# A change to a kernel

A Trainium2 kernel in raw Bass. Each change is traced through the code before it is run; then its result is given, and at the end why.

## The inputs

From the reference program:

~~~python
D_MODEL = 1024
BATCH = 1
SEQ = 512
DEPTH = 2
DEC_BATCH = 8
DEC_SEQ = 8
PAST_LEN = 512
PAGE_SIZE = 128
HEAD_DIM = 64
N_ATTN_HEADS = 8
D_ATTN = N_ATTN_HEADS * HEAD_DIM
D_CONV = D_MODEL - D_ATTN
D_MIX = D_ATTN + D_CONV
D_IN = 3 * D_ATTN + 2 * D_CONV
CONV_WIDTH = 31
CONV_HIST = CONV_WIDTH - 1
DIL_PAIRS = ((128, 1), (512, 4), (2048, 16))
WINDOW_MAX = max(w for w, _ in DIL_PAIRS)
QBLOCK = 128
ROT_DIM = HEAD_DIM // 4
ROPE_THETA = 500000.0
D_FF = -(-8 * D_MODEL // (3 * 256)) * 256
DN_ALPHA = (2 * DEPTH) ** 0.25
DN_BETA = (8 * DEPTH) ** -0.25
LN_EPS = 1e-5
NEG_INF = -1e30
kernel_name = 'hymba_dilated_conformer_decoder_step'
_drawn_inputs = setup_inputs
def setup_inputs(seed: int = 0) -> dict:
    key = jax.random.key(seed)
    ks = jax.random.split(key, 26)
    f32 = jnp.float32
    def nrm(k, shape, scale):
        return jax.random.normal(k, shape, f32) * scale
    buf = min(WINDOW_MAX, PAST_LEN)
    col_scale = jnp.ones((D_IN,), f32).at[2 * D_ATTN:3 * D_ATTN].set(DN_BETA)
    return {
        'x_prompt': nrm(ks[0], (BATCH, SEQ, D_MODEL), 1.0),
        'x_sample': nrm(ks[1], (DEC_BATCH, DEC_SEQ, D_MODEL), 1.0),
        'cache_k': nrm(ks[2], (DEPTH, DEC_BATCH, buf, N_ATTN_HEADS, HEAD_DIM), 1.0),
        'cache_v': nrm(ks[3], (DEPTH, DEC_BATCH, buf, N_ATTN_HEADS, HEAD_DIM), 1.0),
        'state_conv': nrm(ks[4], (DEPTH, DEC_BATCH, CONV_HIST, D_CONV), 0.5),
        'c_prompt': nrm(ks[5], (BATCH, D_MODEL), 1.0),
        'c_sample': nrm(ks[6], (DEC_BATCH, D_MODEL), 1.0),
        'w_in': nrm(ks[7], (DEPTH, D_MODEL, D_IN), D_MODEL ** -0.5) * col_scale,
        'conv_w': nrm(ks[8], (DEPTH, CONV_WIDTH, D_CONV), CONV_WIDTH ** -0.5),
        'conv_b': nrm(ks[9], (DEPTH, D_CONV), 0.02),
        'conv_ln_g': 1.0 + nrm(ks[10], (DEPTH, D_CONV), 0.05),
        'conv_ln_b': nrm(ks[11], (DEPTH, D_CONV), 0.02),
        'beta_attn': 1.0 + nrm(ks[12], (DEPTH, D_ATTN), 0.05),
        'beta_conv': 1.0 + nrm(ks[13], (DEPTH, D_CONV), 0.05),
        'w_out': nrm(ks[14], (DEPTH, D_MIX, D_MODEL), D_MIX ** -0.5 * DN_BETA),
        'ln1_g': 1.0 + nrm(ks[15], (DEPTH, D_MODEL), 0.05),
        'ln1_b': nrm(ks[16], (DEPTH, D_MODEL), 0.02),
        'w_gate': nrm(ks[17], (DEPTH, D_MODEL, D_FF), D_MODEL ** -0.5),
        'w_up': nrm(ks[18], (DEPTH, D_MODEL, D_FF), D_MODEL ** -0.5),
        'w_down': nrm(ks[19], (DEPTH, D_FF, D_MODEL), D_FF ** -0.5 * DN_BETA),
        'ln2_g': 1.0 + nrm(ks[20], (DEPTH, D_MODEL), 0.05),
        'ln2_b': nrm(ks[21], (DEPTH, D_MODEL), 0.02),
        'w_ada': nrm(ks[22], (DEPTH, D_MODEL, 6 * D_MODEL), 0.5 * D_MODEL ** -0.5),
        'b_ada': nrm(ks[23], (DEPTH, 6 * D_MODEL), 0.02),
    }
def setup_inputs(seed=0):
    import zlib
    import numpy as np
    out = dict(_drawn_inputs(seed))
    spreads = {}
    factors = {'conv_b': 8.0, 'conv_ln_g': 8.0, 'conv_ln_b': 31.539, 'beta_attn': 8.0, 'beta_conv': 8.0}
    for name, (base, spread) in spreads.items():
        noise = np.random.default_rng([zlib.crc32(name.encode()), seed]).standard_normal(out[name].shape)
        drawn = base * np.exp(spread * noise) if base else spread * noise
        out[name] = jnp.asarray(drawn.astype(out[name].dtype))
    for name, factor in factors.items():
        out[name] = (out[name] * factor).astype(out[name].dtype)
    return out
~~~

## The kernel

This version passes the check below. Parts that the changes do not touch are left out, as marked.

~~~python
from contextlib import ExitStack
import numpy as np
import concourse.bass as bass
from concourse import mybir
F32 = mybir.dt.float32
F32R = mybir.dt.float32r
ACT = mybir.ActivationFunctionType
ALU = mybir.AluOpType
AX = mybir.AxisListType
P = 128
D = 1024
DEPTH = 2
SEQ = 512
NB, NT = 8, 8
NS = NB * NT
T = SEQ + NS
H = T // 2
HP_ = SEQ - H
KT = D // P
HD = 64
NH = 8
DA = NH * HD
CT = DA // P
FF = 2816
FT = FF // P
CW = 31
HIST = CW - 1
PAST = 512
NVEC = CT * CW + 5 * CT + 4 * KT
# ... lines 30 to 33 left out
HF = 3
LEAST = -3.0e38
M_ORDER = [*range(4, 8), *range(4)]
UNIT = KT * P
N_IN, N_OUT, N_GU = 2 * CT + 3 * CT, KT, 2 * FT
# ... lines 39 to 41 left out
OUT0 = IN0 + N_IN
GU0 = OUT0 + N_OUT
DN0 = GU0 + N_GU
UL = DN0 + N_DN
NC_ = NB + 1
V_EARLY = 2 * DEPTH
V_LATE = 4
A_UNITS, A_SLOTS = KT, 4
# ... lines 50 to 53 left out
ZL = Z_DN + KT // 2
V_CW = 0
V_CB = V_CW + CT * CW
V_CG = V_CB + CT
V_CLB = V_CG + CT
# ... lines 59 to 66 left out
QB = SEQ // P
E_OFF = [P * (q * (q + 1) // 2) for q in range(QB)]
E_ALL = P * QB * (QB + 1) // 2
PT_OFF = [0]
# ... lines 71 to 73 left out
SWAP = [i + 8 if i < 8 else i - 8 if i < 16 else i for i in range(32)]
KS = 5
PER = dict(lo_ready=UL, w_used=UL, hi_ready=UL, z_free=ZL, h_f=2 * KT, hs_f=2 * KT, h_hi=2 * KT, h_lo=2 * KT,
           rope_done=2 * CT, vt_ps=QB + 1, vnat_ready=QB + 1,
           q_zero=1, qk_staged=CT, v_staged=CT, s_ps=3 * NH, s_free=QB * NH, nm_ready=NH, exp_ready=QB * NH, p_ready=NH, pt_ps=QB * NH, pt_ready=QB * NH,
           o_ps=CT, o_free=CT, ss_ps=CT, ss_free=CT, nms_ready=CT, exps_ready=CT, ps_ready=CT, pts_ps=CT, pts_ready=2 * CT,
# ... lines 80 to 87 stand in the diff
    def of(self, ins):
        ins.then_inc(self.sem, 1)
        self.n += 1
        return self.n
    def wait(self, n):
        self.eng.wait_ge(self.sem, n)
    def link(self, ins):
        self.wait(self.of(ins))
    def restart(self):
        if self.n:
            self.wait(self.n)
            self.eng.sem_clear(self.sem)
            self.n = 0
def trunk(nc, xT, cT, ba_d, w_mod1, w_mod2, w_mix, w_dn, kc_d, vc_d, st_d, vec_d, rope_d, eye_d, mp_d, msc_d, msn_d,
          y_d, k_d, v_d, cp_d, cs_d):
    with ExitStack() as ctx:
        def sb(name, shape, dt=F32, where=ctx):
            return where.enter_context(nc.sbuf_tensor("sb_" + name, shape, dt))
        sems = {}
        for name in list(PER) + ["first_consts", "consts", "kc0", "kc1", "vc0", "vc1", "hist", "c_ready", "w_in0", "w_in1", "vec_in", "ada_used", "ada_sb", "ada_t", "ada_out", "mod_ready",
                                 "act_steps", "dve_steps", "pool_steps", "k_st", "v_st", "cv_st", "y_st", "carrier", "z_free1"]:
            sems[name] = ctx.enter_context(nc.semaphore(name))
        w_in = [sems["w_in0"], sems["w_in1"]]
        ada_in = [ctx.enter_context(nc.semaphore(f"ada_in{j}")) for j in range(A_SLOTS)]
        z_free = [sems["z_free"], sems["z_free1"]]
        kc_in = [sems["kc0"], sems["kc1"]]
        vc_in = [sems["vc0"], sems["vc1"]]
        def behind(eng, sem, value):
            eng.wait_ge(sem, value)
            eng.sem_inc(sems["carrier"], 1)
        def nth(l, name, k):
            return l * PER[name] + (k + 1 + FREE.get(name, 0))
# ... lines 120 to 140 left out
        vec = sb("vec", [P, NVEC])
# ... lines 142 to 153 left out
        h_lo = sb("h_lo", [P, KT, T], F32R)
        with ExitStack() as a:
# ... lines 156 to 158 left out
            with ExitStack() as b:
                sqc = sb("sqc", [P, CT, T], where=b)
# ... lines 161 to 170 left out
            with ExitStack() as b:
                E = sb("E", [P, 2, E_ALL], where=b)
                PT = sb("PT", [P, 2, E_ALL], where=b)
# ... lines 174 to 181 left out
                with ExitStack() as d:
                    sdc = sb("sdc", [P, T], where=d)
# ... lines 184 to 188 left out
            with ExitStack() as b:
                sqm = sb("sqm", [P, CT, T], where=b)
# ... lines 191 to 194 left out
        with ExitStack() as a:
            a_hi = sb("a_hi", [P, FT, T], F32R, where=a)
            a_lo = sb("a_lo", [P, FT, T], F32R, where=a)
            gate = sb("gate", [P, T], where=a)
            af = sb("af", [P, T], where=a)
        with ExitStack() as a:
# ... lines 201 to 203 left out
            rest2 = sb("rest2", [P, T], where=a)
            sd = sb("sd", [P, T], where=a)
            rstd = sb("rstd", [P, T], where=a)
            hf = sb("hf", [P, HF, T], where=a)
            acc_x = sb("acc_x", [P, T], where=a)
        SQ, MEAN, ACC = (sq_x, sq_h), (mean_x, mean_h), (acc_x, acc_h)
        KM = 6
        CENTRED = ((0, 3), (3, 6), (6, 7), (7, 8))
        ps = ctx.enter_context(nc.psum_tensor("ps", [P, 8, 512], F32))
        Z = [ps[:, 0:2, 0:H], ps[:, 2:4, 0:H]]
        CONV_STAT = ps[:, 0:2, 0:H]
        STAT = [ps[:, 4:6, 0:H], ps[:, 6:8, 0:H]]
        ada_w = [w_raw[:, 0], w_raw[:, 1], ada_ring[:, 0], ada_ring[:, 1]]
        def halves(t):
            return t.rearrange("p (h n) -> p h n", h=2)
        def by_seq(t):
            return t.rearrange("p (b t) -> p b t", b=NB)
        def ada_before(l):
            return l * V_LATE + V_EARLY
# ... lines 223 to 229 left out
        consts = [(x[:], xT), (rope[:], rope_d), (mp[:], mp_d), (msc[:], msc_d), (msn[:], msn_d)]
# ... lines 231 to 292 left out
        def _(pool):
            st = Steps(pool, s["pool_steps"])
            def modulate(l, q):
                for kt in range(KT):
                    hs, xs = by_seq(hf[:, kt % HF, SEQ:T]), by_seq(x[:, kt, SEQ:T])
                    pool.wait_ge(s["x_hat"], l * 2 * KT + (q * KT + kt + 1))
                    pool.wait_ge(s["h_lo"], l * 2 * KT + (q * KT + kt + 1))
                    st.link(nc.gpsimd.tensor_tensor(hs, xs, h_mul[:, kt, 1:].unsqueeze(2).to_broadcast([P, NB, NT]), ALU.mult))
                    nc.gpsimd.tensor_tensor(hs, hs, h_add[:, kt, 1:].unsqueeze(2).to_broadcast([P, NB, NT]), ALU.add)\
                        .then_inc(s["hs_f"], 1)
                st.restart()
# ... lines 304 to 335 left out
                    nc.gpsimd.tensor_copy(y[:, i, :], acc).then_inc(s["conv_done"], 1)
# ... lines 337 to 352 left out
                        nc.gpsimd.tensor_tensor(x[:, k], x[:, k], rest[:], ALU.subtract).then_inc(s["sub_pool"], 1)
# ... lines 354 to 356 left out
        def _(act):
            st = Steps(act, s["act_steps"])
            def split(l, base, i, n, u):
                j, seq, half = unit(l, base, i, n, u)
                act.wait_ge(w_in[j], half * 16 + 16)
                act.wait_ge(s["w_used"], seq + 1)
                nc.scalar.activation(w_hi[:, j, :], w_raw[:, j, :], ACT.Copy).then_inc(s["hi_ready"], 1)
            def computed(l, base, i, n, u):
                act.wait_ge(s["w_used"], unit(l, base, i, n, u)[1] + 3)
            def modulate(l, q):
                for kt in range(KT + 1):
                    if kt < KT:
                        act.wait_ge(s["x_hat"], l * 2 * KT + (q * KT + kt + 1))
                        act.wait_ge(s["h_lo"], l * 2 * KT + (q * KT + kt + 1))
                        nc.scalar.activation(hf[:, kt % HF, 0:SEQ], x[:, kt, 0:SEQ], ACT.Identity, scale=h_mul[:, kt, 0:1],
                                             bias=h_add[:, kt, 0:1]).then_inc(s["h_f"], 1)
                    if kt:
                        k = kt - 1
                        act.wait_ge(s["h_f"], nth(l, "h_f", q * KT + k))
                        act.wait_ge(s["hs_f"], nth(l, "hs_f", q * KT + k))
                        nc.scalar.activation(h_hi[:, k, :], hf[:, k % HF, :], ACT.Copy).then_inc(s["h_hi"], 1)
            def restore(kt, g, b):
                xt = x[:, bass.ds(kt, 1), :].rearrange("p o n -> p (o n)")
                nc.scalar.activation(xt, xt, ACT.Identity, scale=g[:, bass.ds(kt, 1)], bias=b[:, bass.ds(kt, 1)])\
                    .then_inc(s["ln_done"], 1)
            def gated(l, dst, u, m, g):
                scale = mod[:, bass.ds(m + g, 1), 0] if not isinstance(m, int) else mod[:, m + g, 0:1]
                nc.scalar.activation(dst[:, 0:H], Z[u][:, 0], ACT.Copy, scale=scale).then_inc(s["gm_act"], 1)
                nc.scalar.activation(dst[:, H:SEQ], Z[u][:, 1, 0:HP_], ACT.Copy, scale=scale).then_inc(s["gm_act"], 1)
            def squares(l, q, c):
# ... lines 387 to 398 stand in the diff
                nc.scalar.activation(halves(rest[:]), STAT[0], ACT.Copy, scale=1.0 / D).then_inc(s["ln_mean"], 1)
                act.wait_ge(s["ln_rest"], nth(l, "ln_rest", q))
                nc.scalar.activation(sd[:], rest2[:], ACT.Sqrt, bias=eps).then_inc(s["ln_sd"], 1)
            def ada_copy(v, g, bank):
                act.wait_ge(s["ada_used"], v * A_UNITS + (A_SLOTS + (g + 1) * A_UNITS // 2))
                act.wait_ge(s["ada_t"], v + 1)
                nc.scalar.activation(ada_o[:, g], ps[0:NC_, bank, :], ACT.Copy).then_inc(s["ada_sb"], 1)
            act.wait_ge(s["first_consts"], 16 * len(first_consts))
            nc.scalar.activation(c_in[:], c_in[:], ACT.Silu).then_inc(s["c_ready"], 1)
# ... lines 408 to 410 left out
            for dst, src in consts:
                act.dma_start(dst, src).then_inc(s["consts"], 16)
# ... lines 413 to 415 left out
            act.wait_ge(s["consts"], 16 * len(consts))
            with act.Fori(0, DEPTH) as l:
                act.wait_ge(s["ada_used"], ada_before(l) * A_UNITS + A_SLOTS)
# ... lines 419 to 446 left out
                def attend(i, last):
                    def exps(e):
                        act.wait_ge(s["nm_ready"], l * NH + i * 2 + (e + 1))
# ... lines 450 to 455 left out
                    nc.scalar.activation(Es[:], Es[:], ACT.Exp, bias=nms, scale=SCALE).then_inc(s["exps_ready"], 1)
                    if last:
                        act.wait_ge(s["cv_st"], l * 32 + 32)
                        act.wait_ge(s["conv_done"], nth(l, "conv_done", CT // 2 - 1))
                        act.wait_ge(s["conv_dve"], l + 1)
                        act.wait_ge(s["m_sum"], l + 1)
                        nc.scalar.activation(halves(meanc[:]), CONV_STAT, ACT.Copy, scale=1.0 / DA).then_inc(s["m_mean"], 1)
                        act.wait_ge(s["m_cent"], l + 1)
                        nc.scalar.activation(sqc[:], y[:], ACT.Square).then_inc(s["m_sq"], 1)
                    exps(1)
                    if last:
# ... lines 467 to 479 stand in the diff
                            nc.scalar.activation(PT[:, e, PT_OFF[k]:PT_OFF[k] + n], ps[:, k % 2, 0:n], ACT.Copy)\
                                .then_inc(s["pt_ready"], 1)
# ... lines 482 to 498 stand in the diff
                        own = bass.AP(own.tensor, own.offset, [list(own.ap[0]), [P + 2 * NT, CT], [NH * NT, 2], [1, NT]])
                        nc.scalar.activation(
                            oT[e * HD:(e + 1) * HD, :, bass.ds(i * 2 * NT + SEQ, 2 * NT)]
                            .rearrange("p c (b t) -> p c b t", b=2), own, ACT.Copy).then_inc(s["o_done"], 1)
                def root(q, stat, dst):
                    act.wait_ge(s["m_var"], nth(l, "m_var", q))
                    nc.scalar.activation(halves(dst[:]), stat, ACT.Sqrt, scale=1.0 / DA, bias=eps).then_inc(s["m_sd"], 1)
# ... lines 506 to 509 left out
                act.wait_ge(s["o_free"], nth(l, "o_free", CT - 1))
                nc.scalar.activation(sqm[:], oT[:], ACT.Square).then_inc(s["m_sq"], 1)
                for n, k in enumerate(M_ORDER):
                    if n == CT:
                        root(2, STAT[1], sdm)
                    act.wait_ge(s["m_f"], nth(l, "m_f", n))
                    nc.scalar.activation(h_hi[:, k, :], mt[:, n % 2, :], ACT.Copy).then_inc(s["m_hi"], 1)
                def out_tile(i, u):
                    computed(l, OUT0, i, 2, u)
                    act.wait_ge(z_free[u], z_before(l, i, Z_OUT))
                    gated(l, gm[:, u], u, i * 2 + u, G1)
                with act.Fori(0, N_OUT // 2 - 1) as i:
                    for u in range(2):
                        out_tile(i, u)
                        split(l, OUT0, i, 2, u + 2)
                last = N_OUT // 2 - 1
                out_tile(last, 0)
                split(l, OUT0, last, 2, 2)
# ... lines 528 to 536 stand in the diff
                    computed(l, GU0, i, 2, 0)
                    act.wait_ge(z_free[1], z_before(l, i, Z_GU))
                    nc.scalar.activation(halves(gate[:]), Z[0], ACT.Silu).then_inc(z_free[0], 1)
                    split(l, GU0, i, 2, 2)
                    act.wait_ge(z_free[1], z_taken(l, i, Z_GU))
                    nc.scalar.activation(a_hi[:, i], af[:], ACT.Copy).then_inc(s["a_hi"], 1)
                    split(l, GU0, i, 2, 3)
                    if before:
                        restore(i, vec[:, V_G1:V_G1 + KT], vec[:, V_B1:V_B1 + KT])
# ... lines 546 to 549 left out
                def down(i, last):
                    for u in range(6):
                        if not (last and u >= 4):
                            split(l, DN0, i, 6, u + 2)
                        if u % 3 == 2:
                            computed(l, DN0, i, 6, u)
# ... lines 556 to 566 stand in the diff
            def split(l, base, i, n, u):
                j, seq, _ = unit(l, base, i, n, u)
                dve.wait_ge(s["hi_ready"], seq + 1)
                nc.vector.tensor_tensor(w_lo[:, j, :], w_raw[:, j, :], w_hi[:, j, :].bitcast(F32), ALU.subtract)\
                    .then_inc(s["lo_ready"], 1)
            def computed(l, base, i, n, u):
                dve.wait_ge(s["w_used"], unit(l, base, i, n, u)[1] + 3)
            def affine(g, b, sc, sh):
                g, b = g.unsqueeze(2).to_broadcast([P, KT, NC_]), b.unsqueeze(2).to_broadcast([P, KT, NC_])
                st.of(nc.vector.tensor_tensor(h_mul[:], sc, g, ALU.mult))
                st.link(nc.vector.tensor_tensor(h_add[:], sc, b, ALU.mult))
                st.link(nc.vector.tensor_tensor(h_add[:], h_add[:], sh, ALU.add))
            def modulate(l, q, ahead, scale=None):
                for kt in range(-2, KT + 1):
                    if scale and kt + 2 < KT:
                        scale(kt + 2)
                    if kt == 0:
                        ahead()
                    if kt > 0:
                        k = kt - 1
                        dve.wait_ge(s["h_hi"], nth(l, "h_hi", q * KT + k))
                        nc.vector.tensor_tensor(h_lo[:, k, :], hf[:, k % HF, :], h_hi[:, k, :].bitcast(F32), ALU.subtract)\
                            .then_inc(s["h_lo"], 1)
            def conv_tap(c, w, first=None):
                up = uP[:, c, bass.ds(w, SEQ)]
                us = uS[:, c, :, bass.ds(w, NT)]
                tap, bias = vec[:, bass.ds(w + (V_CW + c * CW), 1)], vec[:, V_CB + c:V_CB + c + 1]
# ... lines 594 to 602 left out
            def residual(l, dst, u, i, m, g, z0, done_gm):
# ... lines 604 to 607 left out
                nc.vector.scalar_tensor_tensor(out=x[:, m, :], in0=x[:, m, :], scalar=ALPHA, in1=dst,
                                               op0=ALU.mult, op1=ALU.add).then_inc(z_free[u], 1)
            def centre(l, q, c):
                if c >= 2:
                    dve.wait_ge(z_free[c - 2], z_taken(l, KT // 2 - 1, (Z_OUT, Z_DN)[q]))
                part = slice(*CENTRED[c])
                n = part.stop - part.start
                nc.vector.tensor_tensor(x[:, part], x[:, part], MEAN[q][:].unsqueeze(1).to_broadcast([P, n, T]), ALU.subtract)\
                    .then_inc(s["ln_cent"], 1)
            def norm_first(l, q):
                dve.wait_ge(s["ln_mean"], nth(l, "ln_mean", 2 * q))
                for c in range(3):
                    centre(l, q, c)
            def norm_last(l, q):
                centre(l, q, 3)
                dve.wait_ge(s["ln_cent"], nth(l, "ln_cent", 4 * q + 3))
                dve.wait_ge(s["ln_mean"], nth(l, "ln_mean", 2 * q + 1))
                st.of(nc.vector.tensor_tensor(rest2[:], rest[:], rest[:], ALU.mult))
                for k in range(KS):
# ... lines 627 to 644 stand in the diff
            def ada_bias(v, bank, dst, bias):
                dve.wait_ge(s["ada_t"], v + 2)
                nc.vector.tensor_tensor(dst, ps[:, bank, 0:KT * NC_].rearrange("p (k c) -> p k c", k=KT),
                                        bias.unsqueeze(2).to_broadcast([P, KT, NC_]), ALU.add).then_inc(s["ada_out"], 1)
            st.restart()
            dve.wait_ge(s["first_consts"], 16 * len(first_consts))
            with dve.Fori(0, V_EARLY) as v:
                ada_bias(v, 2, mod1[:, bass.ds(v * KT, KT)], b_ada[:, bass.ds(v * KT, KT)])
            dve.wait_ge(s["ada_out"], V_EARLY + FREE["ada_out"])
            for l in range(DEPTH):
                sc1 = mod1[:, 2 * l * KT + SC1:2 * l * KT + SC1 + KT]
                st.of(nc.vector.tensor_scalar(sc1, sc1, 1.0, None, ALU.add))
            st.wait(st.n)
# ... lines 658 to 668 stand in the diff
                    computed(l, IN0, i, 2, 1)
                    dve.wait_ge(z_free[0], z_taken(l, i, Z_IN))
                    st.of(nc.vector.tensor_tensor(uP[:, i, HIST:HIST + H], Z[1][:, 0], sg[:, 0:H], ALU.mult))
                    st.of(nc.vector.tensor_tensor(uP[:, i, HIST + H:HIST + SEQ], Z[1][:, 1, 0:HP_], sg[:, H:SEQ], ALU.mult))
                    st.restart()
                    nc.vector.tensor_tensor(uS[:, i, :, HIST:HIST + NT], by_seq(Z[1][:, 1, HP_:H]), by_seq(sg[:, SEQ:T]),
                                            ALU.mult).then_inc(z_free[1], 1)
                    split(l, IN0, i, 2, 3)
                with dve.Fori(0, CT) as i:
                    for u in range(2):
                        behind(dve, z_free[u], z_taken(l, i, Z_IN + CT))
                        st.of(nc.vector.stream_shuffle(zswap[:], zraw[:, u, :], SWAP))
                        st.of(nc.vector.tensor_tensor(zcos[:], zraw[:, u, :], rope[:, 0, :], ALU.mult))
                        st.wait(st.n - 1)
                        st.link(nc.vector.tensor_tensor(zswap[:], zswap[:], rope[:, 1, :], ALU.mult))
                        nc.vector.tensor_tensor(qk[:, i * 2 + u, :], zcos[:], zswap[:], ALU.add)\
                            .then_inc(s["rope_done"], 1)
# ... lines 686 to 760 left out
                    nc.vector.tensor_scalar(Es[:], Es[:], rdens[:, 0:1], None, ALU.mult).then_inc(s["ps_ready"], 1)
# ... lines 762 to 791 left out
                def scaled(n0, sd_, rstd_, which, src, beta):
                    dve.wait_ge(s["m_sd"], nth(l, "m_sd", which))
                    st.link(nc.vector.reciprocal(rstd_[:], sd_[:]))
                    for c in range(CT + 1):
# ... lines 796 to 801 left out
                        if c:
                            n = n0 + c - 1
                            dve.wait_ge(s["m_hi"], nth(l, "m_hi", n))
                            nc.vector.tensor_tensor(h_lo[:, M_ORDER[n], :], mt[:, n % 2, :], h_hi[:, M_ORDER[n], :].bitcast(F32),
                                                    ALU.subtract).then_inc(s["m_lo"], 1)
# ... lines 807 to 811 left out
                behind(dve, s["ln_done"], nth(l, "ln_done", KT - 1))
                def out_tile(i, u):
                    computed(l, OUT0, i, 2, u)
                    residual(l, gm[:, u], u, i, i * 2 + u, G1, Z_OUT, l * 4 * KT + i * 4 + (2 * u + 2))
                with dve.Fori(0, N_OUT // 2 - 1) as i:
                    for u in range(2):
                        out_tile(i, u)
                        split(l, OUT0, i, 2, u + 2)
                    st.restart()
                last = N_OUT // 2 - 1
                out_tile(last, 0)
                split(l, OUT0, last, 2, 2)
                norm_first(l, 0)
# ... lines 825 to 831 stand in the diff
                    computed(l, GU0, i, 2, 1)
                    dve.wait_ge(z_free[0], z_taken(l, i, Z_GU))
                    dve.wait_ge(s["a_lo"], l * FT + i + FREE["a_lo"])
                    nc.vector.tensor_tensor(halves(af[:]), Z[1], halves(gate[:]), ALU.mult).then_inc(z_free[1], 1)
                    dve.wait_ge(s["a_hi"], l * FT + i + 1)
                    nc.vector.tensor_tensor(a_lo[:, i], af[:], a_hi[:, i].bitcast(F32), ALU.subtract).then_inc(s["a_lo"], 1)
                    split(l, GU0, i, 2, 3)
                behind(dve, s["ln_done"], nth(l, "ln_done", 2 * KT - 1))
                def down(i, last):
                    for u in range(6):
                        if not (last and u >= 4):
                            split(l, DN0, i, 6, u + 2)
# ... lines 844 to 847 left out
                        if last and u == 2:
                            norm_first(l, 1)
                            sc = mod1[:, bass.ds(l * 2 * KT + (2 * KT + SC1), KT)]
                            sh = mod1[:, bass.ds(l * 2 * KT + (2 * KT + SH1), KT)]
                            affine(vec[:, V_G2:V_G2 + KT], vec[:, V_B2:V_B2 + KT], sc, sh)
                            for j, v0 in enumerate((V_G2, V_B2)):
                                st.of(nc.vector.tensor_copy(pend[:, j], vec[:, v0:v0 + KT]))
                            st.wait(st.n)
                            dve.sem_inc(s["vec_used"], 1)
                    st.restart()
                with dve.Fori(0, KT // 2 - 1) as i:
# ... lines 859 to 869 stand in the diff
        def _(pe):
            def product(l, base, i, n, u, hi, lo, k0, nk, z, first=True, last=True):
                j, seq, _ = unit(l, base, i, n, u)
                pe.wait_ge(s["lo_ready"], seq + 3)
                for k in range(nk):
                    w = slice(k * P, (k + 1) * P)
                    for t, (a, b) in enumerate(((w_hi, hi), (w_lo, hi), (w_hi, lo))):
                        for h in range(2):
                            ins = nc.tensor.matmul(z[:, h], a[:, j, w], b[:, k0 + k, h * H:(h + 1) * H],
                                                   start=first and k == 0 and t == 0, stop=last and k == nk - 1 and t == 2)
                ins.then_inc(s["w_used"], 1)
            def products_by_tile(l, base, order, parts_ready):
                pe.wait_ge(s["lo_ready"], unit(l, base, 0, 2, 1)[1] + 3)
                for n, k in enumerate(order):
                    parts_ready(n)
                    w = slice(k * P, (k + 1) * P)
                    for u in range(2):
                        for t, (a, b) in enumerate(((w_hi, h_hi), (w_lo, h_hi), (w_hi, h_lo))):
                            for h in range(2):
                                ins = nc.tensor.matmul(Z[u][:, h], a[:, u, w], b[:, k, h * H:(h + 1) * H],
                                                       start=n == 0 and t == 0, stop=n == KT - 1 and t == 2)
                        if n == KT - 1:
                            ins.then_inc(s["w_used"], 1)
            def h_ready(l, q):
                return lambda n: pe.wait_ge(s["h_lo"], nth(l, "h_lo", q * KT + n))
            def column_sums(src, stat, tiles, start=True, stop=True):
                for h in range(2):
                    for k in tiles:
                        ins = nc.tensor.matmul(stat[:, h], ones[:], src[:, k, h * H:(h + 1) * H],
                                               start=start and k == tiles[0], stop=stop and k == tiles[-1])
                return ins
            def norm_first(l, q, z0):
                pe.wait_ge(z_free[0], l * ZL + (z0 + KT // 2))
                pe.wait_ge(z_free[1], l * ZL + (z0 + KT // 2))
                pe.wait_ge(s["ln_acc"], nth(l, "ln_acc", q))
# ... lines 905 to 921 stand in the diff
                pe.wait_ge(ada_in[q % A_SLOTS], v * 32 + (g + 1) * 16)
                for k in range(2):
                    ins = nc.tensor.matmul(ps[0:NC_, bank, :], c_in[:, 2 * q + k, :], ada_w[q % A_SLOTS][:, k * 512:(k + 1) * 512],
                                           start=q + k == 0, stop=2 * q + k == KT - 1)
                ins.then_inc(s["ada_used"], 1)
            def ada_turn(v, bank):
                pe.wait_ge(s["ada_out"], v + 1)
                behind(pe, s["ada_sb"], v * 2 + 4)
                for c in range(KT):
                    ins = nc.tensor.transpose(ps[:, bank, c * NC_:(c + 1) * NC_],
                                              ada_o[:, c // 4, c % 4 * P:(c % 4 + 1) * P], eye[0:NC_, 0:NC_])
                ins.then_inc(s["ada_t"], 1)
# ... lines 934 to 939 left out
            with pe.Fori(0, DEPTH) as l:
                for u in range(2):
                    pe.wait_ge(z_free[u], z_before(l, 0, Z_IN))
# ... lines 943 to 949 left out
                for t in range(QB + 1):
# ... lines 951 to 953 left out
                    for c in range(CT):
                        ins = nc.tensor.transpose(ps[0:rows, 4 + t % 4, c * P:(c + 1) * P], vT[:, c, t * P:t * P + rows], eye[:])
                    ins.then_inc(s["vt_ps"], 1)
                behind(pe, s["vnat_ready"], nth(l, "vnat_ready", QB))
                def head_scores(i, e):
                    f = slice(e * HD, (e + 1) * HD)
                    pe.wait_ge(s["s_free"], (l * NH + i * 2) * QB + (e + 1) * QB)
                    for q in range(QB):
                        bank, o = S_BANK[q]
                        ins = nc.tensor.matmul(ps[:, bank, o:o + (q + 1) * P], Qst[f, q * P:(q + 1) * P],
# ... lines 964 to 966 left out
                def scores(i):
                    pe.wait_ge(s["qk_staged"], l * CT + i + 1)
                    head_scores(i, 0)
                    for b in range(2):
# ... lines 971 to 974 left out
                        for c in range(CT):
                            ins = nc.tensor.matmul(ps[rows, 7, 0:NS], Qbd[:, b, c, :], qk[:, CT + c, SEQ:T],
                                                   start=c == 0, stop=c == CT - 1)
                    ins.then_inc(s["ss_ps"], 1)
                def pair(i, last=False):
                    def turn(e):
                        for k in range(QB):
                            pe.wait_ge(s["p_ready"], (l * NH + i * 2) * QB + (e + 1) * QB)
                            pe.wait_ge(s["pt_ready"], (l * NH + i * 2) * QB + (e * QB + k + 1))
                            for q in range(k, QB):
                                o = E_OFF[q] + k * P
                                ins = nc.tensor.transpose(ps[:, k % 2, (q - k) * P:(q - k + 1) * P], E[:, e, o:o + P], eye[:])
# ... lines 987 to 989 left out
                    def outputs(e):
                        f = slice(e * HD, (e + 1) * HD)
                        for k in range(QB):
                            n = (QB - k) * P
                            pe.wait_ge(s["pt_ready"], (l * NH + i * 2) * QB + (e * QB + k + 1 + FREE["pt_ready"]))
                            ins = nc.tensor.matmul(ps[f, 2, k * P:SEQ], Vst[:, k, f], PT[:, e, PT_OFF[k]:PT_OFF[k] + n],
# ... lines 996 to 998 left out
                    if last:
                        pe.wait_ge(s["pt_ready"], (l * NH + i * 2) * QB + FREE["pt_ready"])
                        pe.wait_ge(s["conv_done"], nth(l, "conv_done", CT // 2 - 1))
                        pe.wait_ge(s["conv_dve"], l + 1)
                        pe.wait_ge(s["ada_out"], v + 1)
                        column_sums(y, CONV_STAT, range(CT)).then_inc(s["m_sum"], 1)
                    head_scores(i, 1)
                    pe.wait_ge(s["o_free"], l * CT + i + 1)
                    for q in range(A_UNITS // 2):
                        ada_unit(v, 0, q, 2)
                    if last:
                        pe.wait_ge(s["m_sq"], nth(l, "m_sq", 0))
                        column_sums(sqc, CONV_STAT, range(CT)).then_inc(s["m_var"], 1)
                        pe.wait_ge(s["m_sd"], nth(l, "m_sd", 0))
                    pe.wait_ge(s["s_free"], (l * NH + i * 2) * QB + (2 * QB + FREE["s_free"]))
                    pe.wait_ge(s["ada_out"], v + 1)
                    turn(0)
                    pe.wait_ge(s["ada_sb"], v * 2 + 3)
                    pe.wait_ge(s["v_staged"], l * CT + i + 1)
# ... lines 1018 to 1027 stand in the diff
                    nc.tensor.transpose(ps[0:NS, 7, 0:P], Es[:, PAST:T], eye[:]).then_inc(s["pts_ps"], 1)
                    ada_turn(v, 0)
                    pe.wait_ge(s["pts_ready"], (l * CT + i) * 2 + 2)
                    for b in range(2):
                        rows = slice(b * HD, (b + 1) * HD)
                        pe.wait_ge(vc_in[b], (l * CT + i) * 16 + 16)
                        for k in range(QB):
# ... lines 1035 to 1040 stand in the diff
                    ins.then_inc(s["ost_ps"], 1)
                scores(0)
                with pe.Fori(0, CT - 1) as i:
                    pair(i)
                    pe.wait_ge(s["o_done"], (l * CT + i) * 2 + 2)
# ... lines 1046 to 1054 stand in the diff
                        product(l, OUT0, i, 2, u, h_hi, h_lo, 0, KT, Z[u])
                last = N_OUT // 2 - 1
                for u in range(2):
                    pe.wait_ge(z_free[u], z_before(l, last, Z_OUT))
# ... lines 1059 to 1065 stand in the diff
                with pe.Fori(1, FT) as i:
                    for u in range(2):
                        pe.wait_ge(z_free[u], z_before(l, i, Z_GU))
                        product(l, GU0, i, 2, u, h_hi, h_lo, 0, KT, Z[u])
                def down(i, last):
                    for u in range(6):
                        r = u % 3
                        if r == 0:
                            pe.wait_ge(z_free[u // 3], z_before(l, i, Z_DN))
                        pe.wait_ge(s["a_lo"], nth(l, "a_lo", sum(DN_K[:r + 1]) - 1))
# ... lines 1076 to 1085 stand in the diff
    f = np.float32
    v = {k: np.asarray(a) for k, a in v.items()}
    def fm(a):
        return a.T.reshape(-1, P, a.shape[0]).transpose(1, 0, 2)
    def tiles(w):
        k, m = w.shape
        return w.reshape(k // P, P, m // P, P).transpose(2, 1, 0, 3).reshape(m // P, P, k)
    mix = []
    for l in range(DEPTH):
# ... lines 1095 to 1136 left out
    ins = dict(
# ... lines 1138 to 1157 left out
    cs = r["cs_d"].transpose(0, 3, 4, 2, 1).reshape(DEPTH, NB, HIST, DA)
# ... lines 1159 to 1161 left out
~~~

## The check

Each version is built for the chip and then run in the instruction-level simulator with its race detector on. The run must end, and the outputs must be finite and agree with the reference within bounds. A version can fail by a data race, a semaphore race, a deadlock, NaN or inf, wrong values, a read of memory that it has not written, or a refusal by the build. The simulator fills memory that was never written with NaN and refuses most reads of bytes that still belong to an earlier tile.

## Change 1, to the kernel above

~~~diff
--- before.py
+++ after.py
@@ -80,8 +80,8 @@
            os_ps=CT, os_ready=CT, ost_ps=CT, o_done=2 * CT, conv_done=CT // 2, conv_dve=1, m_sum=1, m_mean=1, m_cent=1, m_sq=3, m_var=3,
            m_sd=3, m_norm=1, cz=CT, m_f=2 * CT, m_hi=2 * CT, m_lo=2 * CT, gm_act=4 * KT, ln_sum=4, ln_mean=4,
            ln_cent=8, ln_acc=2, vec_used=1,  ln_sq=8, ln_var=2, ln_rest=2, ln_sd=2, x_hat=2 * KT, sub_pool=2 * (KT - KS), ln_done=2 * KT, a_hi=FT, a_lo=FT, hist_zero=1)
-FREE = dict(lo_ready=2, w_used=2, z_free=1, ada_used=A_SLOTS, ada_sb=2, ada_t=1, ada_out=1, s_free=QB, s_ps=6, pt_ps=2 * QB,
-            pt_ready=2, o_ps=1, o_free=1, ss_ps=1, ps_ready=1, pts_ps=1, os_ps=1, rope_done=2, conv_done=1, x_hat=KT, vec_used=1, h_lo=HF, a_lo=1)
+FREE = dict(sub_pool=KT - KS, lo_ready=2, w_used=2, z_free=1, ada_used=A_SLOTS, ada_sb=2, ada_t=1, ada_out=1, s_free=QB, s_ps=6, pt_ps=2 * QB,
+            pt_ready=2, o_ps=1, o_free=1, ss_ps=1, ps_ready=1, pts_ps=1, os_ps=1, rope_done=2, conv_done=1, vec_used=1, h_lo=HF, a_lo=1)
 class Steps:
     def __init__(self, eng, sem):
         self.eng, self.sem, self.n = eng, sem, 0
@@ -387,12 +387,13 @@
                 act.wait_ge(s["ln_cent"], nth(l, "ln_cent", 4 * q + c))
                 part = slice(*CENTRED[c])
                 nc.scalar.activation(SQ[q][:, part], x[:, part], ACT.Square).then_inc(s["ln_sq"], 1)
-            def norm_first(l, q):
+            def norm_first(l, q, n):
                 act.wait_ge(s["ln_sum"], nth(l, "ln_sum", 2 * q))
                 nc.scalar.activation(halves(MEAN[q][:]), STAT[0], ACT.Copy, scale=1.0 / (KM * P)).then_inc(s["ln_mean"], 1)
-                squares(l, q, 0)
-            def norm_last(l, q, ahead):
-                for c in range(1, 4):
+                for c in range(n):
+                    squares(l, q, c)
+            def norm_last(l, q, n, ahead):
+                for c in range(n, 4):
                     squares(l, q, c)
                 ahead()
                 act.wait_ge(s["ln_sum"], nth(l, "ln_sum", 2 * q + 1))
@@ -467,13 +468,6 @@
                         root(0, CONV_STAT, sdc)
                     ada_copy(ada_before(l) + i, 0, 2)
                     for e in range(2):
-                        if last and e:
-                            act.wait_ge(s["m_norm"], l + 1)
-                            for c in range(CT):
-                                nc.scalar.activation(y[:, c, :], y[:, c, :], ACT.Silu, scale=vec[:, V_CG + c:V_CG + c + 1],
-                                                     bias=vec[:, V_CLB + c:V_CLB + c + 1]).then_inc(s["cz"], 1)
-                            act.wait_ge(s["cz"], nth(l, "cz", CT - 1))
-                            nc.scalar.activation(sqc[:], y[:], ACT.Square).then_inc(s["m_sq"], 1)
                         for k in range(QB):
                             n = (QB - k) * P
                             act.wait_ge(s["pt_ps"], (l * NH + i * 2) * QB + (e * QB + k + 1 + FREE["pt_ps"]))
@@ -482,17 +476,24 @@
                     ada_copy(ada_before(l) + i, 1, 6)
                     act.wait_ge(s["o_ps"], l * CT + i + 2)
                     nc.scalar.activation(oT[:, i, 0:SEQ], ps[:, 2, :], ACT.Copy).then_inc(s["o_free"], 1)
-                    if last:
-                        root(1, STAT[0], sdc)
-                        act.wait_ge(s["ada_used"], ada_before(l) * A_UNITS + (V_LATE * A_UNITS + A_SLOTS))
-                        for u in range(2):
-                            split(l, OUT0, 0, 2, u)
                     act.wait_ge(s["pts_ps"], l * CT + i + 2)
                     nc.scalar.activation(PTs[:, 0:QB, :], ps[:, 3, :].rearrange("p (k n) -> p k n", k=QB), ACT.Copy)\
                         .then_inc(s["pts_ready"], 1)
                     nc.scalar.activation(PTs[0:NS, QB, :], ps[0:NS, 7, 0:P], ACT.Copy).then_inc(s["pts_ready"], 1)
+                    if last:
+                        act.wait_ge(s["m_norm"], l + 1)
+                        for c in range(CT):
+                            nc.scalar.activation(y[:, c, :], y[:, c, :], ACT.Silu, scale=vec[:, V_CG + c:V_CG + c + 1],
+                                             bias=vec[:, V_CLB + c:V_CLB + c + 1]).then_inc(s["cz"], 1)
+                        act.wait_ge(s["cz"], nth(l, "cz", CT - 1))
+                        nc.scalar.activation(sqc[:], y[:], ACT.Square).then_inc(s["m_sq"], 1)
                     act.wait_ge(s["os_ps"], l * CT + i + 2)
                     nc.scalar.activation(Os[:], ps[:, 3, :], ACT.Copy).then_inc(s["os_ready"], 1)
+                    if last:
+                        act.wait_ge(s["ada_used"], ada_before(l) * A_UNITS + (V_LATE * A_UNITS + A_SLOTS))
+                        for u in range(2):
+                            split(l, OUT0, 0, 2, u)
+                        root(1, STAT[0], sdc)
                     act.wait_ge(s["ost_ps"], l * CT + i + 1)
                     for e in range(2):
                         own = ps[e * HD:(e + 1) * HD, 7, e * NT:]
@@ -528,9 +529,9 @@
                 act.wait_ge(s["k_st"], l * 16 + 16)
                 act.wait_ge(s["v_st"], l * 16 + 16)
                 act.wait_ge(s["cv_st"], l * 32 + 32)
-                norm_first(l, 0)
+                norm_first(l, 0, 1)
                 out_tile(last, 1)
-                norm_last(l, 0, lambda: split(l, OUT0, last, 2, 3))
+                norm_last(l, 0, 1, lambda: split(l, OUT0, last, 2, 3))
                 modulate(l, 1)
                 nc.scalar.preload_act_table(ACT.Silu)
                 def gate_up(i, before):
@@ -556,11 +557,11 @@
                             act.wait_ge(z_free[u // 3], z_before(l, i, Z_DN))
                             gated(l, (gate, af)[u // 3], u // 3, i * 2 + u // 3, G2)
                         if last and u == 2:
-                            norm_first(l, 1)
+                            norm_first(l, 1, 3)
                 with act.Fori(0, KT // 2 - 1) as i:
                     down(i, False)
                 down(KT // 2 - 1, True)
-                norm_last(l, 1, lambda: None)
+                norm_last(l, 1, 3, lambda: None)
         @block.vector
         def _(dve):
             st = Steps(dve, s["dve_steps"])
@@ -627,18 +628,20 @@
                     if k >= 3:
                         dve.wait_ge(s["ln_sq"], nth(l, "ln_sq", 4 * q + 1))
                     st.of(nc.vector.tensor_tensor(x[:, k], x[:, k], rest[:], ALU.subtract))
+                    if k == (4, 2)[q]:
+                        dve.wait_ge(s["ln_var"], nth(l, "ln_var", q))
+                        nc.vector.scalar_tensor_tensor(out=halves(rest2[:]), in0=STAT[1], scalar=1.0 / D, in1=halves(rest2[:]),
+                                                       op0=ALU.mult, op1=ALU.subtract).then_inc(s["ln_rest"], 1)
                 st.wait(st.n)
-                dve.wait_ge(s["ln_var"], nth(l, "ln_var", q))
-                nc.vector.scalar_tensor_tensor(out=halves(rest2[:]), in0=STAT[1], scalar=1.0 / D, in1=halves(rest2[:]),
-                                               op0=ALU.mult, op1=ALU.subtract).then_inc(s["ln_rest"], 1)
                 dve.wait_ge(s["ln_sd"], nth(l, "ln_sd", q))
                 st.link(nc.vector.reciprocal(rstd[:], sd[:]))
             def normalise(l, q, k):
                 if k >= KS:
-                    dve.wait_ge(s["sub_pool"], nth(l, "sub_pool", q * (KT - KS) + k - KS))
+                    dve.wait_ge(s["sub_pool"], l * PER["sub_pool"] + (q * (KT - KS) + k - KS + 1))
                 nc.vector.tensor_tensor(x[:, k], x[:, k], rstd[:], ALU.mult).then_inc(s["x_hat"], 1)
             st.of(nc.vector.memset(ones[:], 1.0))
             st.of(nc.vector.memset(eps, EPS))
+            st.of(nc.vector.memset(rstd[:], 1.0))
             st.of(nc.vector.memset(pend[:, 0], 1.0))
             st.of(nc.vector.memset(pend[:, 1], 0.0))
             st.of(nc.vector.memset(mod1[:, V_EARLY * KT:], 0.0))
@@ -658,11 +661,12 @@
             affine(pend[:, 0], pend[:, 1], mod1[:, SC1:SC1 + KT], mod1[:, SH1:SH1 + KT])
             st.restart()
             dve.sem_inc(s["mod_ready"], 1)
+            dve.wait_ge(s["consts"], 16 * len(consts))
             with dve.Fori(0, DEPTH) as l:
                 def in_splits():
                     for u in range(2):
                         split(l, IN0, 0, 2, u)
-                modulate(l, 0, in_splits)
+                modulate(l, 0, in_splits, lambda k: normalise(l, 0, k))
                 st.restart()
                 with dve.Fori(0, CT) as i:
                     split(l, IN0, i, 2, 2)
@@ -825,7 +829,7 @@
                 affine(vec[:, V_G1:V_G1 + KT], vec[:, V_B1:V_B1 + KT], mod[:, SC2:SC2 + KT], mod[:, SH2:SH2 + KT])
                 out_tile(last, 1)
                 norm_last(l, 0)
-                modulate(l, 1, lambda: split(l, OUT0, last, 2, 3), lambda k: normalise(l, 0, k))
+                modulate(l, 1, lambda: split(l, OUT0, last, 2, 3), lambda k: normalise(l, 1, k))
                 st.restart()
                 with dve.Fori(0, FT) as i:
                     split(l, GU0, i, 2, 2)
@@ -859,11 +863,10 @@
                     down(i, False)
                 down(KT // 2 - 1, True)
                 norm_last(l, 1)
-                for k in range(KT):
-                    normalise(l, 1, k)
-                behind(dve, s["x_hat"], nth(l, "x_hat", 2 * KT - 1))
                 st.restart()
             for k in range(KT):
+                normalise(DEPTH, 0, k)
+                dve.wait_ge(s["x_hat"], DEPTH * 2 * KT + k + 1)
                 nc.vector.tensor_scalar(x[:, k], x[:, k], pend[:, 0, k:k + 1], pend[:, 1, k:k + 1], ALU.mult, ALU.add)\
                     .then_inc(s["ln_done"], 1)
         @block.tensor
@@ -905,17 +908,20 @@
                 for h in range(2):
                     ins = nc.tensor.matmul(STAT[0][:, h], ones[:], ACC[q][:, h * H:(h + 1) * H], start=True, stop=True)
                 ins.then_inc(s["ln_sum"], 1)
-            def norm_last(l, q):
+            def norm_squares(l, q, c, last=False):
+                pe.wait_ge(s["ln_sq"], nth(l, "ln_sq", 4 * q + c))
+                return column_sums(SQ[q], STAT[1], range(*CENTRED[c]), c == 0, last)
+            def norm_middle(l, q, cs):
                 pe.wait_ge(s["ln_mean"], nth(l, "ln_mean", 2 * q))
                 pe.wait_ge(s["ln_cent"], nth(l, "ln_cent", 4 * q + 2))
                 column_sums(x, STAT[0], (KM,), True, False)
-                pe.wait_ge(s["ln_sq"], nth(l, "ln_sq", 4 * q))
-                column_sums(SQ[q], STAT[1], range(*CENTRED[0]), True, False)
+                for c in cs:
+                    norm_squares(l, q, c)
+            def norm_last(l, q, cs):
                 pe.wait_ge(s["ln_cent"], nth(l, "ln_cent", 4 * q + 3))
                 column_sums(x, STAT[0], (KM + 1,), False, True).then_inc(s["ln_sum"], 1)
-                for c in range(1, 4):
-                    pe.wait_ge(s["ln_sq"], nth(l, "ln_sq", 4 * q + c))
-                    ins = column_sums(SQ[q], STAT[1], range(*CENTRED[c]), False, c == 3)
+                for c in cs:
+                    ins = norm_squares(l, q, c, c == cs[-1])
                 ins.then_inc(s["ln_var"], 1)
             def ada_unit(v, g, q, bank):
                 pe.wait_ge(s["ada_sb"], v * 2 + (g + 1))
@@ -1018,10 +1024,6 @@
                     outputs(0)
                     turn(1)
                     outputs(1).then_inc(s["o_ps"], 1)
-                    if last:
-                        pe.wait_ge(s["s_free"], (l * NH + NH) * QB + FREE["s_free"])
-                        pe.wait_ge(s["m_sq"], nth(l, "m_sq", 1))
-                        column_sums(sqc, STAT[0], range(CT)).then_inc(s["m_var"], 1)
                     pe.wait_ge(s["ps_ready"], l * CT + i + 2)
                     for k in range(QB):
                         nc.tensor.transpose(ps[:, 3, k * P:(k + 1) * P], Es[:, k * P:(k + 1) * P], eye[:])
@@ -1035,6 +1037,10 @@
                             nc.tensor.matmul(ps[rows, 3, :], PTs[:, k, rows], vc[:, b, k, :], start=k == 0, stop=False)
                         ins = nc.tensor.matmul(ps[rows, 3, :], PTs[0:NS, QB, rows], vnat[0:NS, QB, :], start=False, stop=True)
                     ins.then_inc(s["os_ps"], 1)
+                    if last:
+                        pe.wait_ge(s["s_free"], (l * NH + NH) * QB + FREE["s_free"])
+                        pe.wait_ge(s["m_sq"], nth(l, "m_sq", 1))
+                        column_sums(sqc, STAT[0], range(CT)).then_inc(s["m_var"], 1)
                     pe.wait_ge(s["os_ready"], l * CT + i + 1)
                     for c in range(CT):
                         ins = nc.tensor.transpose(ps[:, 7, c * P:(c + 1) * P], Os[:, c * P:(c + 1) * P], eye[:])
@@ -1046,9 +1052,12 @@
                     scores(i + 1)
                 pair(CT - 1, True)
                 pe.wait_ge(s["o_done"], nth(l, "o_done", 2 * CT - 1))
-                pe.wait_ge(s["m_sq"], nth(l, "m_sq", 2))
-                column_sums(sqm, STAT[1], range(CT)).then_inc(s["m_var"], 1)
-                products_by_tile(l, OUT0, M_ORDER, lambda n: pe.wait_ge(s["m_lo"], nth(l, "m_lo", n)))
+                def m_ready(n):
+                    if n == 2:
+                        pe.wait_ge(s["m_sq"], nth(l, "m_sq", 2))
+                        column_sums(sqm, STAT[1], range(CT)).then_inc(s["m_var"], 1)
+                    pe.wait_ge(s["m_lo"], nth(l, "m_lo", n))
+                products_by_tile(l, OUT0, M_ORDER, m_ready)
                 with pe.Fori(1, N_OUT // 2 - 1) as i:
                     for u in range(2):
                         pe.wait_ge(z_free[u], z_before(l, i, Z_OUT))
@@ -1059,7 +1068,8 @@
                     product(l, OUT0, last, 2, u, h_hi, h_lo, 0, KT, Z[u])
                     if u == 0:
                         norm_first(l, 0, Z_OUT)
-                norm_last(l, 0)
+                norm_middle(l, 0, (0,))
+                norm_last(l, 0, (1, 2, 3))
                 for u in range(2):
                     pe.wait_ge(z_free[u], z_before(l, 0, Z_GU))
                 products_by_tile(l, GU0, range(KT), h_ready(l, 1))
@@ -1076,10 +1086,12 @@
                         product(l, DN0, i, 6, u, a_hi, a_lo, sum(DN_K[:r]), DN_K[r], Z[u // 3], r == 0, r == 2)
                         if last and u == 2:
                             norm_first(l, 1, Z_DN)
+                        if last and u == 4:
+                            norm_middle(l, 1, (0, 1, 2))
                 with pe.Fori(0, KT // 2 - 1) as i:
                     down(i, False)
                 down(KT // 2 - 1, True)
-                norm_last(l, 1)
+                norm_last(l, 1, (3,))
 def kernel(**v):
     import concourse.bacc as bacc
     from concourse.bass_utils import run_bass_kernel_spmd
~~~

### Trace

**Step 1. Inventory, in diff order.**
- `FREE`: gains `sub_pool=3`, loses `x_hat=8`. This shifts `nth` for both names.
- ACT `norm_first`/`norm_last`: a count `n` moves squares (`SQ[q]`, `ln_sq`) between them.
- ACT `attend(last)`: the Silu of `y`, the second `sqc` square, the OUT0 splits and `root(1)` move later.
- ACT callers pass n=1 for q=0 and n=3 for q=1.
- DVE `norm_last`: the `rest2` `scalar_tensor_tensor` moves inside the subtract loop, before `st.wait(st.n)`.
- DVE `normalise`: plain `sub_pool` count; `rstd` memset to 1.0; wait on `consts`; `normalise(l, 0, k)` inside `modulate(l, 0)`; `normalise(l, 1, k)` inside `modulate(l, 1)`; the tail calls `normalise(DEPTH, 0, k)` and the `behind` on `x_hat` goes.
- PE: `norm_squares`, `norm_middle`, `norm_last(cs)`. Banks 4-5 (STAT[0]) and 6-7 (STAT[1]).
- PE `pair(last)`: the `sqc` sums into STAT[0] move behind `os_ps`.
- PE: `sqm` sums into STAT[1] move to n == 2 of the OUT0 tile products.
- PE `down`: `norm_middle` after u == 4.

**Step 2. `x_hat` counts.** `modulate(l, q)` waits for `l*16 + q*8 + kt + 1`. Without a preset, layer 0 q=0 needs 1..8, and `normalise(0, 0, k)` supplies them. q=1 needs 9..16, from `normalise(0, 1, k)`. Layer 1 needs 17..24 and 25..32. The tail waits for `DEPTH*16 + k + 1`, 33..40, from `normalise(2, 0, k)`. The numbers agree.

**Step 3. `sub_pool` counts.** With three initial credits, layer 0 q=0 waits 1, 2, 3 for k=5, 6, 7. Pool's first norm brings 4..6, and `normalise(0, 1, 5)` waits 0+3+0+1 = 4. The second brings 7..9, and `normalise(1, 0, 5)` waits 6+1 = 7. The tail waits 13..15, equal to 3+12. The code that posts the credits is left out. Given them, the counts close.

**Step 4. Layer 0 scaling.** Is `x` loaded and `rstd` written before `x*rstd`? `dve.wait_ge(s["consts"], 16 * len(consts))` covers all five loads, and the memset is followed by `st.restart()`. A factor of 1.0 leaves `x` unchanged. Whether a preamble buffer shares `rstd`'s bytes is in left-out allocation lines, so it stays unknown.

**Step 5. Deadlock question in `attend(last)`.** ACT now posts `pts_ready` and only then waits for `m_norm`. PE, after `outputs(1)`, needs `ps_ready`, gives `pts_ps`, needs `pts_ready`, gives `os_ps`, then needs `m_sq` index 1. ACT's square gives that before ACT waits for `os_ps`. PE then posts `m_var` index 1 and waits for `os_ready`, which ACT posts before it waits in `root(1)`. The OUT0 splits need `ada_used`, whose last units PE has already issued. No cycle appears in the printed lines. The DVE part around `m_norm` is left out.

**Step 6. PSUM in the moved conv sums.** STAT[0] is banks 4-5. `s_free` at its final count precedes the matmuls, so the scores there have been read. The surrounding sample work uses banks 3 and 7. `sqc` is rewritten only after `m_norm`, the same gate as before the move.

**Step 7. `m_ready(2)`.** PE works on Z (banks 0-3), then at n=2 puts `sqm` sums into banks 6-7. A start there clears bits only in those banks. ACT posts the square before its `M_ORDER` loop, and `root(2)` is reached at n=4, needing only `m_var` index 2. PE needs `m_lo` 0 and 1 first, which depend on the conv half. `o_done` covers ACT's read of bank 7. No cycle.

**Step 8. Norm 1 in `down`, last trip.** After product u=2, PE gives `ln_sum`; ACT gives `ln_mean`; DVE centres groups 0, 1, 2, with group 2 waiting only for `z_free[0]`. ACT squares groups 0..2 and then carries on splitting. PE does products 3 and 4, then `norm_middle` waits `ln_mean`, `ln_cent` group 2 and three `ln_sq`. None needs PE's product 5. `norm_squares` starts at c=0 and stops at c=3. For q=0 the calls give c=0, then 1, 2, 3. Both chains are whole.

**Step 9. The moved `rest2` instruction.** The producer is
`st.of(nc.vector.tensor_tensor(rest2[:], rest[:], rest[:], ALU.mult))`.
`of` only increments `dve_steps`; it waits for nothing. The consumer is now at k=4 (q=0) or k=2 (q=1):
`nc.vector.scalar_tensor_tensor(out=halves(rest2[:]), in0=STAT[1], ..., in1=halves(rest2[:]) ...)`.
It reads and overwrites `rest2`. Previously `st.wait(st.n)` stood between them. That wait now follows the loop.

Do the waits that remain carry the order? On q=0 the sequence is: multiply, subtracts 0, 1, 2, a wait on `ln_sq` index 1, subtracts 3 and 4, a wait on `ln_var`, then the consumer. On q=1: multiply, subtracts 0, 1, 2, `ln_var`, consumer. `ln_var` comes from PE after `ln_sq` group 3 and `ln_cent` group 3. ACT's square of group 3 waits only for `ln_cent`. DVE posted `ln_cent` before issuing the multiply. So neither semaphore can imply that the multiply has completed, and no `dve_steps` wait is in between.

**Step 10. Do the intervening DVE operations order it?** The Trainium skill's VectorE page says the drain between operations does not make a same-engine read-after-write safe, and that Vector dependencies of this kind need a semaphore. It also reports that one intervening operation removed the measured staleness on silicon, so values might survive there. The check, however, is a race detector that goes by ordering. This kernel waits even with an intervening operation: the rope code issues the `zswap` shuffle, then the `zcos` multiply, then `st.wait(st.n - 1)` before `zswap` is read. The new tail likewise waits for `x_hat` from its own engine. The `rest2` pair has nothing equivalent. The finding is a read and write of `rest2` unordered with its earlier write, on every schedule, first met in layer 0's first norm.

**Step 11. Remaining places.** The subtracts on `x[:, k]` are still waited by `st.wait(st.n)` before `normalise`. `rstd` is linked. The consumer's STAT[1] read waits for PE's final sum, so the bank does not collide. The operands are one PSUM and one SBUF tensor, which is legal. For h_hi possibly sharing bytes with SQ[1], writing it needs `x_hat`, hence `rstd`, `ln_sd` and `ln_var`, so the sums are finished.

**Step 12. Weighing.** Counts, deadlock chains and banks close as far as printed. The one fault present on every schedule is the lost self-wait on `rest2`. The forecast is a data race report; the remaining doubt is whether the detector accepts in-order execution across several intervening Vector operations.

Verdict before the run: it fails with a data race (chance of passing: 22 in 100).

### Result

The version failed with a data race.

~~~text
RaceCondition: Single-core race (core 0)
READ(sb_rest2) without proper synchronization with prior op WRITE(sb_rest2) which is DVE instruction #522, but this READ is only synchronized with DVE instructions through #521.
Prior Instruction I-3377 : DVE TensorTensor wait:S[ln_mean]>=R[DVE_tmp_3374] out=[dt.float32@sb_rest2_set:[[576, 128], [1, 576]]] in=[dt.float32@sb_rest_set:[[576, 128], [1, 576]], dt.float32@sb_rest_set:[[576, 128], [1, 576]]] op=AluOpType.mult  update:S[dve_steps]++1
Current Instruction I-3390 : DVE TensorScalarPtr wait:S[ln_var]>=R[DVE_tmp_3387] out=[dt.float32@sb_rest2_set:[[576, 128], [1, 576]]] in=[dt.float32@ps_set+3072:[[4096, 128], [512, 2], [1, 288]], 0.0009765625, dt.float32@sb_rest2_set:[[576, 128], [1, 576]]] op0=AluOpType.mult reverse0=False op1=AluOpType.subtract reverse1=False apply_transpose=False is_tensor_scalar_addr=False is_scalar_tensor_tensor=True is_tensor_tensor_scan=False negate_second_output=False  update:S[ln_rest]++1
~~~

## Trying a fix

Step 9 found this fault. I-3377 is its multiply, DVE instruction #522, counted on dve_steps; I-3390 is its moved consumer, synchronized only through #521. The repair can supply a wait for the multiply's own count, before the consumer.

~~~diff
--- before.py
+++ after.py
@@ -630,4 +630,5 @@
                     st.of(nc.vector.tensor_tensor(x[:, k], x[:, k], rest[:], ALU.subtract))
                     if k == (4, 2)[q]:
+                        st.wait(st.n - k - 1)
                         dve.wait_ge(s["ln_var"], nth(l, "ln_var", q))
                         nc.vector.scalar_tensor_tensor(out=halves(rest2[:]), in0=STAT[1], scalar=1.0 / D, in1=halves(rest2[:]),
~~~

After subtract k, k + 1 steps follow the multiply, so st.n - k - 1 is its count for both norms: five back at k=4, three back at k=2. Later uncounted steps come from the same engine after the counted one, as with the rope code's st.wait(st.n - 1). The wait needs only issued work, so it adds no deadlock. The doubt is a hidden fault in the preset credits or in the bytes that rstd may share. Chance of passing: 77 in 100.

The patched version passed the check.

The run confirms that waiting for the multiply's own count orders the read of `rest2` in both norms; the patched version was not run on a chip. The patch cures the fault and keeps the moved instruction where the change put it. It gives up only the freedom to reach that instruction before the multiply has completed, and the subtracts need not be complete. The pass shows no second fault that the check can see.

## Why change 1 failed

The deciding rule is the checker's, and the message states it: a read must be synchronized with its earlier writer, even on one engine. Before the change, `st.wait(st.n)` after the subtract loop did that for `rest2`.

On a chip, harm is unlikely, though not run. The Trainium skill's VectorE page says the drain does not make a same-engine read-after-write safe, yet it measured that one intervening DVE operation removes the staleness. Here five subtracts (q=0) or three (q=1) intervene. The checker does not credit them.

The trace in hindsight. The forecast before the first run was right. Steps 9 and 10 decided it, and both hold: the self-wait on `rest2` was lost, and `ln_var` does not replace it.

The result settles the doubt of steps 10 and 12: the detector does not accept in-order execution across intervening Vector operations. The patched version keeps all else, so the counts of steps 2 and 3, the wait chains of steps 5, 7 and 8 and the bank use of step 6 pass the check.

Steps 3, 4 and 5 rested partly on left-out lines, namely the posting of the `sub_pool` credits, what shares `rstd`'s bytes and the DVE work around `m_norm`, and said so.

To carry over. When a consumer is moved above a wait on its own engine's step count, check that some remaining wait descends from the producer's completion. A cross-engine semaphore whose chain starts at an earlier instruction does not cover a write issued after it.
